# A change to a kernel

A Trainium2 kernel in Tile. Each change is traced through the code before it is run; then its result is given, and at the end why.

## The inputs

From the reference program:

~~~python
D_MODEL = 1024
BATCH = 1
SEQ = 256
DEPTH = 2
GRID_W = 64
CTX_LEN = 256
N_GROUPS = 4
GROUP_W = D_MODEL // 4
MIX_W = 4 * GROUP_W
SUB_W = GROUP_W // N_GROUPS
CHUNK = 128
POOL_WINDOWS = (2, 4, 8, 16)
MLA_HEADS = 4
QK_NOPE = 64
QK_ROPE = 32
V_HEAD = 64
QK_HEAD = QK_NOPE + QK_ROPE
Q_LORA = 3 * D_MODEL // 16
KV_LORA = D_MODEL // 8
ROPE_BASE = 10000.0
Q_BLOCK = 128
D_FF = 7 * D_MODEL // 2
N_EXPERTS = 8
TOP_K = 2
N_ADA = 6
EPS = 1e-6
N_DENSE = (DEPTH + 1) // 2
N_MOE = DEPTH // 2
OFF_A = 0
OFF_B = OFF_A + 2 * GROUP_W
OFF_CQ = OFF_B + GROUP_W
OFF_CKV = OFF_CQ + Q_LORA
OFF_CKR = OFF_CKV + KV_LORA
OFF_D = OFF_CKR + QK_ROPE
IN_W = OFF_D + GROUP_W
kernel_name = 'hybrid_parallel_groups_dit_block'
_drawn_inputs = setup_inputs
def setup_inputs(seed: int = 0) -> dict:
    key = jax.random.key(seed)
    ks = iter(jax.random.split(key, 40))
    def nrm(shape, scale):
        return jax.random.normal(next(ks), shape, jnp.float32) * scale
    def gain(shape, noise=0.02):
        return 1.0 + nrm(shape, noise)
    D = D_MODEL
    return {
        'x': nrm((BATCH, SEQ, D), 1.0),
        'c': nrm((BATCH, D), 1.0),
        'ctx': nrm((BATCH, CTX_LEN, D), 1.0),
        'c_ctx': nrm((D,), 1.0),
        'ada_w': nrm((DEPTH, D, N_ADA * D), 0.5 * D ** -0.5),
        'ada_b': nrm((DEPTH, N_ADA * D), 0.02),
        'norm1_g': gain((DEPTH, D)),
        'w_in': nrm((DEPTH, D, IN_W), D ** -0.5),
        'gmlp_norm_g': gain((DEPTH, GROUP_W)),
        'spatial_w': nrm((DEPTH, N_GROUPS, CHUNK, CHUNK), CHUNK ** -0.5),
        'spatial_b': gain((DEPTH, N_GROUPS, CHUNK)),
        'pool_w': nrm((DEPTH, N_GROUPS, SUB_W, SUB_W), SUB_W ** -0.5),
        'pool_scale': gain((DEPTH, GROUP_W), 0.1),
        'q_norm_g': gain((DEPTH, Q_LORA)),
        'w_uq': nrm((DEPTH, Q_LORA, MLA_HEADS * QK_HEAD), Q_LORA ** -0.5),
        'kv_norm_g': gain((DEPTH, KV_LORA)),
        'w_ukv': nrm((DEPTH, KV_LORA, MLA_HEADS * (QK_NOPE + V_HEAD)), KV_LORA ** -0.5),
        'qk_q_g': gain((DEPTH, QK_HEAD)),
        'qk_k_g': gain((DEPTH, QK_HEAD)),
        'fourier_w': nrm((DEPTH, GROUP_W, GROUP_W), GROUP_W ** -0.5),
        'w_out': nrm((DEPTH, MIX_W, D), MIX_W ** -0.5),
        'norm2_g': gain((DEPTH, D)),
        'ffn_w_gate': nrm((N_DENSE, D, D_FF), D ** -0.5),
        'ffn_w_up': nrm((N_DENSE, D, D_FF), D ** -0.5),
        'ffn_w_down': nrm((N_DENSE, D_FF, D), D_FF ** -0.5),
        'router_w': nrm((N_MOE, D, N_EXPERTS), D ** -0.5),
        'moe_w_gate': nrm((N_MOE, N_EXPERTS, D, D_FF), D ** -0.5),
        'moe_w_up': nrm((N_MOE, N_EXPERTS, D, D_FF), D ** -0.5),
        'moe_w_down': nrm((N_MOE, N_EXPERTS, D_FF, D), D_FF ** -0.5),
    }
def setup_inputs(seed=0):
    import zlib
    import numpy as np
    out = dict(_drawn_inputs(seed))
    spreads = {}
    factors = {'ctx': 5.045,
     'norm1_g': 4.306,
     'gmlp_norm_g': 8.0,
     'spatial_b': 8.0,
     'pool_scale': 2.672,
     'q_norm_g': 8.0,
     'kv_norm_g': 8.0,
     'qk_q_g': 8.0,
     'qk_k_g': 8.0,
     'norm2_g': 3.465}
    for name, (base, spread) in spreads.items():
        noise = np.random.default_rng([zlib.crc32(name.encode()), seed]).standard_normal(out[name].shape)
        drawn = base * np.exp(spread * noise) if base else spread * noise
        out[name] = jnp.asarray(drawn.astype(out[name].dtype))
    for name, factor in factors.items():
        out[name] = (out[name] * factor).astype(out[name].dtype)
    return out
~~~

## The kernel

This version passes the check below. Parts that the changes do not touch are left out, as marked.

~~~python
from contextlib import ExitStack
import numpy as np
import concourse.bass as bass
import concourse.bacc as bacc
import concourse.tile as tile
from concourse import mybir
from concourse.bass_utils import run_bass_kernel_spmd
F32 = mybir.dt.float32
F32R = mybir.dt.float32r
I32 = mybir.dt.int32
AF = mybir.ActivationFunctionType
ALU = mybir.AluOpType
AX = mybir.AxisListType
PSUM = bass.MemoryType.PSUM
D = 1024
T = 256
# ... lines 17 to 24 left out
for _n, _w in (("ident", 128), ("ones", 1), ("sel", 8), ("neghalf", 8), ("tri", 128), ("iota", 128), ("iota64", 128),
# ... lines 26 to 31 left out
for _n, _w in (("n1g", 8), ("n2g", 8), ("adab", 48), ("gmlp", 2), ("pscale", 2), ("qg", 2), ("kvg", 1)):
# ... lines 33 to 42 left out
def _consts():
# ... lines 44 to 46 left out
    put("ident", np.eye(128))
# ... lines 48 to 54 left out
    put("cs256", np.concatenate([np.cos(ang[:, 0::2]), np.sin(ang[:, 0::2]), np.cos(ang[:, 1::2]),
# ... lines 56 to 65 left out
    cosf = np.stack([cos, cos], axis=2).reshape(2, 128, 32)
    sinf = np.stack([-sin, sin], axis=2).reshape(2, 128, 32)
    put("cos", cosf.transpose(1, 0, 2).reshape(128, 64))
    put("sin", sinf.transpose(1, 0, 2).reshape(128, 64))
# ... lines 70 to 75 left out
    put("invc", ic.transpose(1, 0, 2).reshape(128, 512))
    e = np.arange(8)
    put("lt8", (e[None, :] < e[:, None]).astype(np.float32).reshape(1, 64))
    put("neghalf", -0.5)
    return c
def _pt(v):
    return v.reshape(-1, 128).T
def _layout(i):
    a = {}
    a["cst"] = _consts()
    a["cT"] = np.stack([_pt(i["c"][0]), _pt(i["c_ctx"])], axis=2).reshape(128, 16)
    tok = np.concatenate([i["x"][0], i["ctx"][0]], axis=0)
    a["xT"] = tok.reshape(2, 256, 8, 128).transpose(0, 3, 2, 1).reshape(2, 128, 2048)
    for l in range(2):
# ... lines 90 to 97 left out
        ps("adab", _pt(i["ada_b"][l]))
# ... lines 99 to 104 left out
        kv = i["w_ukv"][l].reshape(128, 4, 2, 64).transpose(0, 2, 1, 3).reshape(128, 512)
# ... lines 106 to 110 left out
        pb("ws", i["spatial_w"][l].transpose(2, 0, 1).reshape(128, 512))
        bs = np.repeat(i["spatial_b"][l].reshape(2, 2, 1, 128), 64, axis=2).reshape(2, 128, 128)
        pb("bs", bs.transpose(1, 0, 2).reshape(128, 256))
# ... lines 114 to 117 left out
        pb("wp", wp.reshape(128, 256))
        pb("wf", i["fourier_w"][l].reshape(2, 128, 256).transpose(1, 0, 2).reshape(128, 512))
        if l == 1:
            pb("rw", i["router_w"][0].reshape(8, 128, 8).transpose(1, 0, 2).reshape(128, 64))
# ... lines 122 to 126 left out
        cat = np.concatenate(cols, axis=1)
        wi = np.empty((5, 128, 2048), np.float32)
        cat = cat.reshape(8, 128, 5, 256)
        for u in range(5):
            c5 = cat[:, :, u]
            if u < 3:
                wi[u] = c5.reshape(8, 128, 2, 128).transpose(1, 2, 0, 3).reshape(128, 2048)
            else:
                wi[u] = c5.transpose(1, 0, 2).reshape(128, 2048)
        a[f"win{l}"] = wi
        a[f"wcq{l}"] = w[:, 768:896].reshape(8, 128, 128).transpose(1, 0, 2).reshape(128, 1024)
        w = i["w_out"][l]
        if l == 0:
            w = w.reshape(8, 128, 4, 2, 128).transpose(2, 1, 3, 0, 4)
# ... lines 141 to 147 stand in the diff
        o = np.empty((n, NCH, 3, 128, 2048), np.float32)
        if fm:
            for q, w in enumerate((g, u)):
                w = w.reshape(n, 8, 128, NCH, 2, 128).transpose(0, 3, 2, 4, 1, 5)
                o[:, :, q] = w.reshape(n, NCH, 128, 2048)
        else:
            w = np.stack([g, u]).reshape(2, n, 2, 4, 128, NCH, 256).transpose(1, 5, 2, 4, 3, 0, 6)
            o[:, :, :2] = w.reshape(n, NCH, 2, 128, 2048)
        o[:, :, 2] = d.reshape(n, NCH, 2, 128, 1024).transpose(0, 1, 3, 2, 4).reshape(n, NCH, 128, 2048)
        return o.reshape(n * NCH * 3, 128, 2048)
# ... lines 158 to 160 left out
def build(tc, I, out):
    nc = tc.nc
    V, S, G, PE = nc.vector, nc.scalar, nc.gpsimd, nc.tensor
# ... lines 164 to 168 left out
    per, per_close = pool("per", bufs=1, side="left")
    sm, sm_close = pool("sm", bufs=4, side="left")
    wps = []
    turns = {"raw": 0, "split": 0, "unit": 0}
    def weights(name, nraw, nw):
        wps.append((*pool(name, bufs=2, side="left"), nraw, nw))
# ... lines 175 to 184 left out
    def raw_unit(src, n=2048):
        turns["unit"] += 1
        i = turns["unit"] % (len(more) + sum(w[2] for w in wps))
        if i < len(more):
            r = more[i]()
            if isinstance(r, list):
                for k, h in enumerate(r):
                    nc.sync.dma_start(h, src[:, k * 1024:k * 1024 + 1024])
                return r
        else:
            wp, bufs = ring("raw")
            r = wp.tile([128, n], F32, tag="raw", bufs=bufs, name="raw")
        newest[:] = [nc.sync.dma_start(r, src).ins]
        return r
    def split(r):
        wp, bufs = ring("split")
        hi = wp.tile([128, 1024], F32R, tag="wh", bufs=bufs, name="wh")
        S.activation(hi, r, AF.Copy)
        lo = wp.tile([128, 1024], F32R, tag="wl", bufs=bufs, name="wl")
        V.tensor_tensor(out=lo, in0=r, in1=hi.bitcast(F32), op=ALU.subtract)
        return hi, lo
    def halves(src, n=2048):
        r = raw_unit(src, n)
        return [split(h) for h in (r if isinstance(r, list) else [r[:, a:a + 1024] for a in range(0, n, 1024)])]
    def mm3(o, wh, wl, rh, rl, start, stop, **kw):
        PE.matmul(o, wh, rh, start=start, stop=False, **kw)
        PE.matmul(o, wh, rl, start=False, stop=False, **kw)
        PE.matmul(o, wl, rh, start=False, stop=stop, **kw)
    def hilo(hi, lo, src):
        S.activation(hi, src, AF.Copy)
        V.tensor_tensor(out=lo, in0=src, in1=hi.bitcast(F32), op=ALU.subtract)
# ... lines 216 to 222 left out
    prb = [None, None]
    early = CST["tri"][0]
    nc.sync.dma_start(cT, I["cT"])
    nc.sync.dma_start(cst[:, :early], I["cst"][:, :early])
    nc.sync.dma_start(prs[0], I["prs0"])
    def load_prb(l):
        prb[l] = per.tile([128, NPRB], F32, tag="prb", name=f"prb{l}")
        nc.sync.dma_start(prb[l], I[f"prb{l}"])
    def ps_(l, n, a=0, w=1):
        return prs[l][:, PRS[n][0] + a:PRS[n][0] + a + w]
    def pb_(l, n):
        return prb[l][:, PRB[n][0]:PRB[n][1]]
    ident = C("ident")
    ones = C("ones")
    ada = [per.tile([128, 48, 2], F32, name=f"ada{l}") for l in range(2)]
    c32 = per.tile([128, 8, 32], F32, name="c32")
    V.memset(c32, 0.0)
    S.activation(c32[:, :, 0:2], cT, AF.Silu)
    def adav(l, j, kt, s):
        return ada[l][:, j * 8 + kt, s:s + 1]
# ... lines 243 to 245 left out
    def temps(name, **bufs):
        nonlocal tp_close, tq_close
        if tp_close is not None:
            tp_close()
            tq_close()
        tq, tq_close = pool(name + "q", bufs=1, side="right")
        tm, tp_close = pool(name, bufs=1, side="right")
        NB.update(bufs)
        tp.update({k: tq if k in ("t1", "t2") else tm for k in bufs})
    def t8(name, dt=F32R, shape=(128, 8, 256)):
        return a8.tile(list(shape), dt, tag="a8", name=name)
    def tt(tag, name, shape, dt=F32):
        return tp[tag].tile(list(shape), dt, tag=tag, bufs=NB[tag], name=name)
    def t4(name, shape=(128, 4, 256)):
        return tt("t4", name, shape)
    def t3(name):
        return tt("t3", name, (128, 2, 4, 96))
    def t2(name, shape=(128, 2, 256), dt=F32):
        return tt("t2", name, shape, dt)
    def t1(name, shape=(128, 256)):
        return tt("t1", name, shape)
    def ta(name, shape=(128, 256)):
        return tt("ta", name, shape)
# ... lines 269 to 302 stand in the diff
        r = sm.tile([128, 8], F32, tag="rs", bufs=12, name="rs")
        G.tensor_tensor(out=r[:, :n], in0=ms[:, :n], in1=C("neghalf", 0, n), op=ALU.pow)
        return r
    def stats(*ss):
        n = len(ss)
        ps = PS()
        for kt in range(8):
            j = kt % 4
            for i, s in enumerate(ss):
                sq = t1("sq")
                S.activation(sq, xs[s][:, kt], AF.Square)
                PE.matmul(ps[32 * j:32 * j + 32, i * 256:i * 256 + 256], ones.to_broadcast([128, 32]), sq, start=kt < 4 and i == 0,
                          stop=kt >= 4 and i == n - 1, tile_position=(0, 32 * j), skip_group_check=True)
        sb = t2("ssb", (128, 512))
        S.activation(sb[:, :n * 256], ps[:, :n * 256], AF.Copy)
        pt = PS()
        for t in range(2 * n):
            PE.matmul(pt[:, t:t + 1], sb[:, t * 128:t * 128 + 128], C("sel", 0, 1), start=True, stop=True)
        r = rstd(pt[:, :2 * n], 2 * n, D)
        R = []
        for i in range(n):
            pr = PS()
            for t in range(2):
                PE.transpose(pr[:, t * 128:t * 128 + 128], r[:, 2 * i + t:2 * i + t + 1].to_broadcast([128, 128]), ident)
            R.append(tt("R", "R", (128, 256)))
            S.activation(R[i], pr[:, :256], AF.Copy)
        return R if n > 1 else R[0]
    def modulate(l, n, jsh, jsc, s, R, kts, hi, lo=None):
        a, w = kts[0], len(kts)
        g = sm.tile([128, 8], F32, tag="gs", bufs=6, name="gs")
        V.scalar_tensor_tensor(g[:, :w], ada[l][:, jsc * 8 + a:jsc * 8 + a + w, s], 1.0, ps_(l, n, a, w), op0=ALU.add,
                               op1=ALU.mult)
        for i, kt in enumerate(kts):
            t_ = t1("nm")
            V.scalar_tensor_tensor(t_, xs[s][:, kt], g[:, i:i + 1], R, op0=ALU.mult, op1=ALU.mult)
            sh = adav(l, jsh, kt, s)
            S.activation(hi[:, kt], t_, AF.Identity, bias=sh)
            if lo is not None:
                V.scalar_tensor_tensor(lo[:, kt], t_, sh, hi[:, kt].bitcast(F32), op0=ALU.add, op1=ALU.subtract)
    ALL = list(range(8))
    def fm(w, xhl, n=256, kts=range(8), ps=None):
        ps = PW() if ps is None else ps
        last = len(xhl) - 1
# ... lines 346 to 351 left out
    def tm(ws, xhl):
        pss = [PW() for _ in xhl]
# ... lines 354 to 365 left out
    def kv_in(l, st, ps_ckv, ps_g1, c0):
        st.ckvg = ta("ckvg")
        S.activation(st.ckvg, ps_ckv[:, c0:c0 + 256], AF.Copy, scale=ps_(l, "kvg"))
        sq = ta("ckvs")
        S.activation(sq, ps_ckv[:, c0:c0 + 256], AF.Square)
        st.g1 = ta("g1")
        V.tensor_copy(st.g1[64:96], ps_g1[64:96, c0:c0 + 256])
        ss = PS()
# ... lines 374 to 376 left out
        kp = PS()
        st.k = t3("k")
        for t in range(2):
            PE.transpose(kp[:, 32 * t:32 * t + 32], st.g1[64:96, t * 128:t * 128 + 128], ident[64:96, 64:96])
        for t in range(2):
            V.tensor_copy(st.k[:, t, :, 64:96], kp[:, None, 32 * t:32 * t + 32].to_broadcast([128, 4, 32]))
    def q_in1(l, st, ps_g1, c0):
        st.cq1s = ta("cq1s", (64, 256))
        S.activation(st.cq1s, ps_g1[:64, c0:c0 + 256], AF.Square)
        st.cq1g = ta("cq1g", (64, 256))
        V.tensor_scalar(st.cq1g, ps_g1[:64, c0:c0 + 256], ps_(l, "qg", 1)[:64], None, op0=ALU.mult)
    def q_in0(l, st, ps_cq, c0):
        sq = ta("cq0s")
        S.activation(sq, ps_cq[:, c0:c0 + 256], AF.Square)
        st.cq0g = ta("cq0g")
        S.activation(st.cq0g, ps_cq[:, c0:c0 + 256], AF.Copy, scale=ps_(l, "qg", 0))
        ss = PS()
# ... lines 394 to 397 left out
    def headnorm(z, g, rope):
        zf = z.rearrange("p t h d -> p (t h) d")
        sq = t3("hsq").rearrange("p t h d -> p (t h) d")
        S.activation(sq, zf, AF.Square)
        ss = sm.tile([128, 8], F32, tag="hss", name="hss")
        V.tensor_reduce(out=ss, in_=sq, axis=AX.X, op=ALU.add)
        r = rstd(ss, 8, 96)
        V.tensor_tensor(out=zf, in0=zf, in1=r[:, :, None].to_broadcast([128, 8, 96]), op=ALU.mult)
        V.tensor_tensor(out=zf, in0=zf, in1=g[:, None, :].to_broadcast([128, 8, 96]), op=ALU.mult)
        if rope:
            for t in range(2):
# ... lines 409 to 413 left out
                w = ta("rp", (128, 4, 32))
                w4 = w.rearrange("p h (a b f) -> p h a b f", a=2, b=2)
                for b in range(2):
                    V.tensor_tensor(out=w4[:, :, :, b, :], in0=z4[:, :, :, 1 - b, :],
                                    in1=s4[:, None, :, b, :].to_broadcast([128, 4, 2, 8]), op=ALU.mult)
                V.tensor_tensor(out=zr, in0=zr, in1=co[:, None, :].to_broadcast([128, 4, 32]), op=ALU.mult)
                V.tensor_tensor(out=zr, in0=zr, in1=w, op=ALU.add)
    def head_t(z, name, scale=1.0):
        dst = t4(name, (96, 4, 256))
        for h2 in range(2):
            ps = PS()
            pv = ps.rearrange("p (h t) -> p h t", h=2)
            for h in range(2):
                for t in range(2):
                    PE.transpose(pv[:96, h, t * 128:t * 128 + 128], z[:, t, 2 * h2 + h, :], ident)
            S.activation(dst[:, 2 * h2:2 * h2 + 2, :], pv[:96], AF.Copy, scale=scale)
        return dst
    def kv_up(l, st, rope):
        r, k = st.kr, st.k
        st.v = tt("v", "v", (128, 2, 256))
        for t in range(2):
            ps = PS()
            PE.matmul(ps, st.ckvg[:, t * 128:t * 128 + 128], pb_(l, "wukv"), start=True, stop=True)
            S.activation(k[:, t, :, :64], ps[:, :256].rearrange("p (h d) -> p h d", h=4), AF.Copy,
# ... lines 438 to 441 left out
    def q_up(l, st, rope):
        r = st.qr
        q = t3("q")
        for t in range(2):
            ps = PS()
            PE.matmul(ps[:, :384], st.cq0g[:, t * 128:t * 128 + 128], pb_(l, "wuq0"), start=True, stop=False)
            PE.matmul(ps[:, :384], st.cq1g[:, t * 128:t * 128 + 128], pb_(l, "wuq1")[:64], start=False, stop=True)
            S.activation(q[:, t].rearrange("p h d -> p (h d)"), ps[:, :384], AF.Copy, scale=r[:, t:t + 1])
        headnorm(q, pb_(l, "gq"), rope)
        st.qT = head_t(q, "qT", SCALE)
    def attend(st, keys):
        nk = 2 * len(keys)
        pts = {}
        def soft(h, t):
            sc = PSC()
            for i, ks in enumerate(keys):
                PE.matmul(sc[:, i * 256:i * 256 + 256], st.qT[:, h, t * 128:t * 128 + 128], ks.kT[:, h, :],
                          start=True, stop=True)
            m = sm.tile([128, 6], F32, tag="mx", bufs=6, name="mx")
            V.tensor_reduce(out=m[:, 0:1], in_=sc[:, :nk * 128], axis=AX.X, op=ALU.max, negate=True)
            p = tb("p")
            S.activation(p[:, :nk * 128], sc[:, :nk * 128], AF.Exp, bias=m[:, 0:1], accum_out=m[:, 1:2])
            V.reciprocal(m[:, 2:3], m[:, 1:2])
            V.tensor_scalar(p[:, :nk * 128], p[:, :nk * 128], m[:, 2:3], None, op0=ALU.mult)
            tr = PTR()
            for k in range(nk):
                PE.transpose(tr[:, k * 128:k * 128 + 128], p[:, k * 128:k * 128 + 128], ident)
            pts[h] = tb("pt", (128, 4, 128))
            S.activation(pts[h][:, :nk], tr.rearrange("p (k q) -> p k q", k=4)[:, :nk], AF.Copy)
        def soft2(pr, t):
            sc = PSC()
            for j in range(2):
                PE.matmul(sc[:, j * 256:j * 256 + 256], st.qT[:, 2 * pr + j, t * 128:t * 128 + 128],
                          keys[0].kT[:, 2 * pr + j, :], start=True, stop=True)
            m = sm.tile([128, 6], F32, tag="mx", bufs=6, name="mx")
            V.tensor_reduce(out=m[:, 0:2], in_=sc.rearrange("p (j k) -> p j k", j=2), axis=AX.X, op=ALU.max,
                            negate=True)
            p = tb("p")
            for j in range(2):
                a = slice(j * 256, j * 256 + 256)
                S.activation(p[:, a], sc[:, a], AF.Exp, bias=m[:, j:j + 1], accum_out=m[:, 2 + j:3 + j])
            V.reciprocal(m[:, 4:6], m[:, 2:4])
            p2 = p.rearrange("p (j k) -> p j k", j=2)
            V.tensor_tensor(out=p2, in0=p2, in1=m[:, 4:6, None].to_broadcast([128, 2, 256]), op=ALU.mult)
            tr = PTR()
            for k in range(4):
                PE.transpose(tr[:, k * 128:k * 128 + 128], p[:, k * 128:k * 128 + 128], ident)
            pt = tb("pt", (128, 4, 128))
            S.activation(pt.rearrange("p k q -> p (k q)"), tr, AF.Copy)
# ... lines 491 to 503 left out
        for pr in range(2):
            for t in range(2):
                if nk == 2:
                    steps.append(lambda pr=pr, t=t: (soft2(pr, t), mix(pr, t)))
                    continue
                steps.append(lambda pr=pr, t=t: soft(2 * pr, t))
                steps.append(lambda pr=pr, t=t: (soft(2 * pr + 1, t), mix(pr, t)))
# ... lines 511 to 527 left out
    def gate_mix(l, st):
        ss = sm.tile([128, 2], F32, tag="vss", name="vss")
        for t in range(2):
            S.activation(t1("vsq"), st.va[:, t], AF.Square, accum_out=ss[:, t:t + 1])
# ... lines 532 to 536 left out
        for b in range(2):
            ps = PS()
# ... lines 539 to 543 left out
            y = t1("ya", (128, 2, 128))
            V.scalar_tensor_tensor(y, ps[:, :256].rearrange("p (t c) -> p t c", t=2), ps_(l, "gmlp", b),
                                   bs[:, b, None, :].to_broadcast([128, 2, 128]), op0=ALU.mult, op1=ALU.add)
# ... lines 547 to 549 left out
    def pool_mix(l, st):
        z = st.z
        inv = C("invc").rearrange("p (b t) -> p b t", b=2)
        s2 = t2("s2", (128, 2, 272))
        s4 = t2("s4", (128, 2, 272))
        s8 = s2[:, 1]
        V.tensor_tensor(out=s2[:, :, 1:272], in0=z[:, :, 0:271], in1=z[:, :, 1:272], op=ALU.add)
        V.tensor_tensor(out=s4[:, :, 2:271], in0=s2[:, :, 1:270], in1=s2[:, :, 3:272], op=ALU.add)
        d = t2("df")
        V.tensor_tensor(out=d[:64, 0], in0=s2[:64, 0, 8:264], in1=inv[:64, 0], op=ALU.mult)
        V.tensor_tensor(out=d[64:, 0], in0=s4[64:, 0, 8:264], in1=inv[64:, 0], op=ALU.mult)
        V.tensor_tensor(out=s8[:, 4:269], in0=s4[:, 1, 2:267], in1=s4[:, 1, 6:271], op=ALU.add)
        V.tensor_tensor(out=d[64:, 1], in0=s8[64:, 4:260], in1=s8[64:, 12:268], op=ALU.add)
        V.tensor_tensor(out=d[64:, 1], in0=d[64:, 1], in1=inv[64:, 1], op=ALU.mult)
        V.tensor_tensor(out=d[:64, 1], in0=s8[:64, 8:264], in1=inv[:64, 1], op=ALU.mult)
        V.tensor_tensor(out=d, in0=d, in1=z[:, :, 8:264], op=ALU.subtract)
        wpl = pb_(l, "wp").rearrange("p (b d) -> p b d", b=2)
        for b in range(2):
            ps = PS()
            PE.matmul(ps[:, :256], wpl[:, b, :], d[:, b], start=True, stop=True)
            sc = ps_(l, "pscale", b)
            S.activation(st.mh[:, 2 + b], ps[:, :256], AF.Copy, scale=sc)
            V.scalar_tensor_tensor(st.ml[:, 2 + b], ps[:, :256], sc, st.mh[:, 2 + b].bitcast(F32), op0=ALU.mult,
                                   op1=ALU.subtract)
    def fourier_in(st, pz):
        zd = st.zd = t2("zd")
        z0 = t1("z0")
        S.activation(z0, pz[:, :256], AF.Copy)
        V.tensor_tensor(out=zd[:, 0], in0=z0, in1=pz[:, 256:], op=ALU.add)
        V.tensor_tensor(out=zd[:, 1], in0=z0, in1=pz[:, 256:], op=ALU.subtract)
    def fourier_mix(l, st):
        cs = C("cs256").rearrange("p (t f) -> p t f", t=2)
        y = t2("fy")
        for b in range(2):
            ps = PS()
            for t in range(2):
                PE.matmul(ps[:, t * 256:t * 256 + 256], st.zd[:, t, b * 128:b * 128 + 128], cs[:, t, :], start=True, stop=True)
            a = t2("fa", (128, 2, 128, 2))
            S.activation(a, ps.rearrange("p (r c j) -> p c j r", r=2, c=2), AF.Copy)
            p2 = PS()
# ... lines 590 to 593 left out
        for b in range(2):
            ps = PS()
# ... lines 596 to 598 left out
    def wout(l, s, st):
        def step(u):
            for m, w in enumerate(halves(I[f"wout{l}"][u])):
                d = 2 * u + m
                ps = PW()
# ... lines 604 to 607 left out
                V.scalar_tensor_tensor(x, ps[:, :256], adav(l, 2, d, s), x, op0=ALU.mult, op1=ALU.add)
        return [lambda u=u: step(u) for u in range(4)]
    KORD = [6, 7, 0, 1, 2, 3, 4, 5]
    def u_out(st, b, ps, c0):
        if b == 0:
            st.u = t2("u")
        S.activation(st.u[:, b], ps[:, c0:c0 + 256], AF.Gelu_apprx_tanh)
    def v_out(st, ps):
        st.va = t2("va")
        S.activation(st.va.rearrange("p t f -> p (t f)"), ps, AF.Gelu_apprx_tanh)
    def z_out(st, b, ps, c0):
        if b == 0:
            st.z = t2("z", (128, 2, 272))
            V.memset(st.z[:, :, 0:8], 0.0)
            V.memset(st.z[:, :, 264:272], 0.0)
        V.tensor_copy(st.z[:, b, 8:264], ps[:, c0:c0 + 256])
    def new_mix(st):
        st.mh, st.ml = t8("mh"), t8("ml")
    NPRE = 3
    temps("tp0", t4=3, t3=3, t2=8, t1=4, ta=6, tb=3, v=2, R=2)
    TB = lambda name, shape: tt("tb", name, shape)
    weights("w0", 3, 3)
    pb, pb_close = pool("pb", bufs=2, space=PSUM)
    pq, pq_close = pool("pq0", bufs=1, space=PSUM)
    PB = lambda: pb.tile([128, 512], F32, tag="b", name="b")
    turn = [0]
    def PS():
        turn[0] += 1
        return PB() if turn[0] % 5 > 2 else pq.tile([128, 512], F32, tag="b0", bufs=3, name="b0")
    PSC = PTR = lambda: PS()
    PW = lambda: pq.tile([128, 512], F32, tag="w", bufs=3, name="w")
    x_, c_ = St(), St()
    for s in (0, 1):
        nc.sync.dma_start(xs[s], I["xT"][s])
    big = lambda: [t8("adaw", F32, (128, 2048))]
    adaw[0] = ada0_load(0, big())
    adaw[4] = ada0_load(4, big())
    rw0 = t8("rw0", F32, (128, 2048))
    nc.sync.dma_start(rw0, I["win0"][0])
    adaw[1] = ada0_load(1, [t4("adaw", (128, 1024)) for _ in range(2)])
    for u in (5, 2, 6):
        adaw[u] = ada0_load(u)
    adaw[3] = ada0_load(3, [t2("adaw", (128, 512)) for _ in range(4)])
    adaw[7] = ada0_load(7, [tt(k, "adaw", (128, 512)) for k in ("v", "v", "tb", "tb")])
    R = stats(0, 1)
    ada0_unit(0)
    ada0_unit(4)
    xhl = [(t8("xh0"), t8("xl0")), (t8("xh1"), t8("xl1"))]
    for a in range(4):
        if a:
            with tc.high_priority():
                ada0_unit(a)
                ada0_unit(4 + a)
        for s in (1, 0):
            modulate(0, "n1g", 0, 1, s, R[s], [2 * a, 2 * a + 1], *xhl[s])
        if a == 0:
            ws = [split(rw0[:, 0:1024]), split(rw0[:, 1024:2048])]
            pckv, pg1 = PW(), PW()
        fm(ws[0], xhl, kts=[2 * a, 2 * a + 1], ps=pckv)
        fm(ws[1], xhl, kts=[2 * a, 2 * a + 1], ps=pg1)
    nc.sync.dma_start(cst[:, early:], I["cst"][:, early:])
    load_prb(0)
    def w0_u():
        for b, w in enumerate(halves(I["win0"][1])):
# ... lines 672 to 674 left out
    def w0_v():
        pv = tm(halves(I["win0"][3]), xhl)
        v_out(x_, pv[0])
        v_out(c_, pv[1])
    def w0_z():
        pz = [fm(w, xhl) for w in halves(I["win0"][2])]
# ... lines 681 to 683 left out
    def w0_d():
        pd = tm(halves(I["win0"][4]), xhl)
        fourier_in(x_, pd[0])
        fourier_in(c_, pd[1])
    kv_in(0, c_, pckv, pg1, 256)
    kv_in(0, x_, pckv, pg1, 0)
    kv_up(0, c_, False)
    for st, c0 in ((x_, 0), (c_, 256)):
        q_in1(0, st, pg1, c0)
    pcq = fm(halves(I["wcq0"], 1024)[0], xhl)
    kv_up(0, x_, True)
# ... lines 695 to 703 stand in the diff
    new_mix(c_)
    w_ = wout(0, 0, x_)
    merge([lambda: fourier_mix(0, c_), w_[0], lambda: gate_mix(0, c_)] + w_[1:] + [lambda: pool_mix(0, c_)],
          attend(c_, [c_]))
    fhl = (t8("fh"), t8("fl"))
    modulate(0, "n2g", 3, 4, 0, stats(0), ALL, *fhl)
    for f in wout(0, 1, c_):
        f()
    PS = PB
    pq_close()
    temps("tp1", t4=3, t3=2, t2=6, t1=3, ta=5, v=2, R=1)
    rx, rx_close = pool("rx", bufs=1, side="left")
    def ada_raw(src):
        r = rx.tile([128, 2048], F32, tag="rx", bufs=1, name="rx")
        nc.sync.dma_start(r, src)
        return r
    nc.sync.dma_start(prs[1], I["prs1"])
# ... lines 721 to 745 stand in the diff
        def down(c, hh, hl):
            for m, wd in enumerate(halves(I["ffn"][3 * c + 2])):
                for d in range(8):
                    a = slice(d * 128, d * 128 + 128)
                    o = acc[d // 2][:, (d % 2) * 256:(d % 2) * 256 + 256]
                    last = c == NCH - 1 and m == 1
                    first = c == 0 and m == 0 and d % 2 == 0
                    mm3(o, wd[0][:, a], wd[1][:, a], hh[m], hl[m], first, last and d % 2 == 1,
                        skip_group_check=True)
        prev = None
        for c in range(NCH):
            for f in extra.get(c, []):
                f()
            rg = raw_unit(I["ffn"][3 * c])
            ru = raw_unit(I["ffn"][3 * c + 1])
            hh, hl = [], []
            for m in range(2):
# ... lines 763 to 771 left out
                hh.append(fp.tile([128, 256], F32R, tag="hh", bufs=3, name="hh"))
                hl.append(fp.tile([128, 256], F32R, tag="hl", bufs=3, name="hl"))
                hilo(hh[m], hl[m], g)
            if c:
                down(c - 1, *prev)
            prev = (hh, hl)
        down(NCH - 1, *prev)
        for d in range(8):
            x = xs[s][:, d]
            V.scalar_tensor_tensor(x, acc[d // 2][:, (d % 2) * 256:(d % 2) * 256 + 256], adav(0, 5, d, s), x,
                                   op0=ALU.mult, op1=ALU.add)
    fc = []
    def norm2_c():
        fc.extend((t8("fh"), t8("fl")))
# ... lines 786 to 794 stand in the diff
    load_prb(1)
    x1, c1 = St(), St()
    xhl = []
    def l1_norm():
        xhl.append((t8("xh"), t8("xl")))
        modulate(1, "n1g", 0, 1, 0, stats(0), ALL, *xhl[0])
    def l1_kv():
        new_mix(x1)
        ws = halves(I["win1"][0])
        pckv, pg1 = fm(ws[0], xhl), fm(ws[1], xhl)
# ... lines 805 to 807 left out
    def l1_q():
        pcq = fm(halves(I["wcq1"], 1024)[0], xhl)
        q_in0(1, x1, pcq, 0)
        q_up(1, x1, True)
    def l1_f():
        fourier_in(x1, tm(halves(I["win1"][4]), xhl)[0])
        fourier_mix(1, x1)
    def l1_u():
        for b, w in enumerate(halves(I["win1"][1])):
            u_out(x1, b, fm(w, xhl), 0)
    def l1_v():
        v_out(x1, tm(halves(I["win1"][3]), xhl)[0])
        gate_mix(1, x1)
    def l1_z():
        for b, w in enumerate(halves(I["win1"][2])):
# ... lines 823 to 825 left out
    for c, f in ((0, l1_norm), (3, l1_kv), (4, l1_q)):
        ex1[c].append(f)
    for u in range(8, 24):
        ex1[u - 10 if u > 11 else u - 8].append(lambda u=u: ada1_unit(u))
# ... lines 830 to 835 left out
    TB = lambda name, shape: te.tile(list(shape), F32, tag="tb", name=name)
# ... lines 837 to 840 left out
    def PS():
        turn[0] += 1
        return PSC() if turn[0] % 2 else PTR()
    chain = PS
# ... lines 845 to 849 left out
    PW = fill
    def filler(f):
        def run():
            nonlocal PS
            PS = fill
            f()
            PS = chain
        return run
    chl = [tuple(t8(n, F32R, (128, 8, 258)) for n in ("xh", "xl"))]
    ch, cl = chl[0]
    gc = sm.tile([128, 8], F32, tag="gc", bufs=1, name="gc")
    V.scalar_tensor_tensor(gc, ada[1][:, 8:16, 1], 1.0, ps_(1, "n1g", 0, 8), op0=ALU.add, op1=ALU.mult)
    hilo(ch[:, :, 256:258], cl[:, :, 256:258], ada[1][:, 0:8, 1:2].to_broadcast([128, 8, 2]))
    for kt in range(8):
        g = gc[:, kt:kt + 1]
        S.activation(ch[:, kt, :256], xs[1][:, kt], AF.Copy, scale=g)
# ... lines 866 to 869 left out
    ws = halves(I["win1"][0])
    PW = chain
    pg1, pckv = fm(ws[1], chl, 258), fm(ws[0], chl, 258)
    PW = fill
    cc = [t1("cc") for _ in range(2)]
    for b, (ps, a, z) in enumerate(((pckv, 0, 128), (pg1, 64, 96))):
        V.tensor_tensor(out=cc[b][a:z], in0=ps[a:z, :256], in1=Rc[a:z], op=ALU.mult)
        V.tensor_scalar(cc[b][a:z], cc[b][a:z], ps[a:z, 256:257], None, op0=ALU.add)
# ... lines 878 to 883 left out
    def wout1(u, m, kt):
        if not wacc:
            wacc.extend(pq.tile([128, 512], F32, tag=f"acc{i}", name=f"acc{i}") for i in range(4))
        if m == 0:
            wraw[u] = raw_unit(I["wout1"][u])
# ... lines 889 to 893 left out
    def masks(gm, slots, numbers="iota"):
# ... lines 895 to 898 left out
    g2 = sm.tile([128, 8], F32, tag="g2", bufs=1, name="g2")
    V.scalar_tensor_tensor(g2, ada[1][:, 32:40, 0], 1.0, ps_(1, "n2g", 0, 8), op0=ALU.add, op1=ALU.mult)
    rw = pb_(1, "rw").rearrange("p (k e) -> p k e", k=8)
    V.tensor_tensor(out=c32[:, :, 0:8], in0=rw, in1=g2[:, :, None].to_broadcast([128, 8, 8]), op=ALU.mult)
    ps = fill()
    for kt in range(8):
        PE.matmul(ps[:, 0:8], adav(1, 3, kt, 0).to_broadcast([128, 128]), rw[:, kt], start=kt == 0, stop=kt == 7)
    shl = sm.tile([128, 8], F32, tag="shl", bufs=1, name="shl")
    V.tensor_copy(shl, ps[:, 0:8])
    spares = [t8("spare", F32, (128, 2048)) for _ in range(NPRE)]
# ... lines 909 to 912 left out
    for i in range(NPRE + 1):
        first[i] = old() if i == 2 else spares[i - (i > 2)]
        nc.sync.dma_start(first[i], I["moe"][i])
# ... lines 916 to 919 left out
    PW = PS
# ... lines 921 to 924 left out
    hT = t8("hT", F32)
    NHT = 4
    ps = PS()
    for d in range(8):
        x = xs[0][:, d]
        xlast = V.scalar_tensor_tensor(x, wacc[d // 2][:, (d % 2) * 256:(d % 2) * 256 + 256], adav(1, 2, d, 0), x,
                                       op0=ALU.mult, op1=ALU.add).ins
        sq = t1("sq")
# ... lines 933 to 937 left out
        PE.matmul(o[:, :256], ones.to_broadcast([128, 32]), sq, start=d < 4, stop=False, tile_position=(0, 32 * j),
                  skip_group_check=True)
        PE.matmul(o[:, 256:], c32[:, d, :], x, start=False, stop=d >= 4, tile_position=(0, 32 * j),
                  skip_group_check=True)
    sb = t2("ssb", (128, 512))
    sbi = S.activation(sb, ps, AF.Copy).ins
    ps = PS()
    for t in range(2):
        PE.matmul(ps[:, t:t + 1], sb[:, t * 128:t * 128 + 128], C("sel", 0, 1), start=True, stop=True)
    R = rstd(ps[:, :2], 2, D)
    pt = PS()
    for t in range(2):
        PE.matmul(pt[:, t * 8:8 + t * 8], sb[:, 256 + t * 128:384 + t * 128], C("sel"), start=True, stop=True)
    with tc.issue_after(sbi):
        for d in range(NHT, 8):
            S.activation(hT[:, d], xs[0][:, d], AF.Copy, scale=g2[:, d:d + 1])
    rt = sm.tile([128, 2, 16], F32, bufs=1, name="rt")
    L = sm.tile([128, 2, 8], F32, tag="L", bufs=1, name="L")
    for t in range(2):
        V.scalar_tensor_tensor(L[:, t], pt[:, t * 8:8 + t * 8], R[:, t:t + 1], shl, op0=ALU.mult, op1=ALU.add)
    la = L[:, :, None, :].to_broadcast([128, 2, 8, 8])
    lb = L[:, :, :, None].to_broadcast([128, 2, 8, 8])
    gt = t1("gt", (128, 2, 8, 8))
    eq = t1("eq", (128, 2, 8, 8))
    V.tensor_tensor(out=gt, in0=la, in1=lb, op=ALU.is_gt)
    V.tensor_tensor(out=eq, in0=la, in1=lb, op=ALU.is_equal)
    lt8 = C("lt8").rearrange("p (e j) -> p e j", e=8)
    V.tensor_tensor(out=eq, in0=eq, in1=lt8[:, None].to_broadcast([128, 2, 8, 8]), op=ALU.mult)
    V.tensor_tensor(out=gt, in0=gt, in1=eq, op=ALU.add)
    gate, slot = rt[:, :, 0:8], rt[:, :, 8:16]
    sel = sm.tile([128, 2, 8], F32, tag="sel", bufs=1, name="sel")
    selr = sm.tile([128, 2, 8], F32, tag="selr", bufs=1, name="selr")
    V.tensor_reduce(out=sel, in_=gt, axis=AX.X, op=ALU.add)
    V.tensor_scalar(selr, sel, 1.5, None, op0=ALU.is_lt)
    pp = PS()
    PE.matmul(pp[:, 0:16], C("tri"), selr.rearrange("p t e -> p (t e)"), start=True, stop=False)
    PE.matmul(pp[:, 8:16], ones.to_broadcast([128, 128]), selr[:, 0], start=False, stop=True)
    V.tensor_scalar(slot, selr, -1e4, 1e4, op0=ALU.mult, op1=ALU.add)
    V.tensor_tensor(out=slot, in0=slot, in1=pp[:, :16].rearrange("p (t e) -> p t e", t=2), op=ALU.add)
    gm0 = t2("gm", (128, 2, 1, 128))
    last_mask = masks(gm0, [[slot[:, t, 0:1] for t in range(2)]])
    ht = t8("ht", F32, (128, 2, 1024))
    for t in range(2):
        for k4 in range(2):
            ps = fill()
            for k in range(4):
                PE.transpose(ps[:, k * 128:k * 128 + 128], hT[:, k4 * 4 + k, t * 128:t * 128 + 128], ident)
            a = slice(k4 * 512, k4 * 512 + 512)
            if k4:
                V.tensor_scalar(ht[:, t, a], ps, R[:, t:t + 1], None, op0=ALU.mult)
            else:
                S.activation(ht[:, t, a], ps, AF.Copy, scale=R[:, t:t + 1])
    NR = NE - 1
    cap = sm.tile([128, 8], F32, tag="cap", bufs=1, name="cap")
    slr = sm.tile([128, 4, NR], F32, tag="slr", bufs=1, name="slr")
    cnti = sm.tile([128, 2], I32, tag="cnti", bufs=1, name="cnti")
    ordi = sm.tile([128, NR], I32, tag="ordi", bufs=1, name="ordi")
    with tc.issue_after(last_mask):
        mxl = sm.tile([128, 2, 4], F32, tag="mxl", bufs=1, name="mxl")
        V.tensor_reduce(out=mxl[:, :, 0], in_=L, axis=AX.X, op=ALU.max)
        V.tensor_tensor(out=L, in0=L, in1=mxl[:, :, 0:1].to_broadcast([128, 2, 8]), op=ALU.subtract)
        S.activation(gate, L, AF.Exp)
        V.tensor_tensor(out=gate, in0=gate, in1=selr, op=ALU.mult)
        V.tensor_reduce(out=mxl[:, :, 1], in_=gate, axis=AX.X, op=ALU.add)
        V.reciprocal(mxl[:, :, 2], mxl[:, :, 1])
        V.tensor_tensor(out=gate, in0=gate, in1=mxl[:, :, 2:3].to_broadcast([128, 2, 8]), op=ALU.mult)
        cnt = sm.tile([128, 8], F32, tag="cnt", bufs=1, name="cnt")
        pp = PS()
        for t in range(2):
            PE.matmul(pp[:, 0:8], ones.to_broadcast([128, 128]), selr[:, t], start=t == 0, stop=t == 1)
        V.tensor_copy(cnt, pp[:, 0:8])
        r3 = [128, NR, NR]
        ca = cnt[:, None, 1:8].to_broadcast(r3)
        cb = cnt[:, 1:8, None].to_broadcast(r3)
        rg = t1("rg", tuple(r3))
        re_ = t1("rq", tuple(r3))
        V.tensor_tensor(out=rg, in0=ca, in1=cb, op=ALU.is_gt)
        V.tensor_tensor(out=re_, in0=ca, in1=cb, op=ALU.is_equal)
        V.tensor_tensor(out=re_, in0=re_, in1=lt8[:, 1:8, 1:8], op=ALU.mult)
        V.tensor_tensor(out=rg, in0=rg, in1=re_, op=ALU.add)
        rk = sm.tile([128, NR], F32, tag="rk", bufs=1, name="rk")
        V.tensor_reduce(out=rk, in_=rg, axis=AX.X, op=ALU.add)
        pm = t1("pm", tuple(r3))
        V.tensor_tensor(out=pm, in0=rk[:, None, :].to_broadcast(r3), in1=C("iota", 0, NR)[:, :, None].to_broadcast(r3),
                        op=ALU.is_equal)
        V.tensor_tensor(out=rg, in0=pm, in1=C("iota", 1, 8)[:, None, :].to_broadcast(r3), op=ALU.mult)
        V.tensor_reduce(out=rk, in_=rg, axis=AX.X, op=ALU.add)
        V.tensor_copy(ordi, rk)
        r4 = [128, 4, NR, NR]
        pg = t1("pg", tuple(r4))
        V.tensor_tensor(out=pg, in0=rt.rearrange("p t (a e) -> p (t a) e", a=2)[:, :, None, 1:8].to_broadcast(r4),
                        in1=pm[:, None].to_broadcast(r4), op=ALU.mult)
        V.tensor_reduce(out=slr, in_=pg, axis=AX.X, op=ALU.add)
        V.memset(cap[:, 0:1], 128.0)
        V.tensor_scalar(cap[:, 1:8], pm[:, 0], 64.0, 64.0, op0=ALU.mult, op1=ALU.add)
        V.tensor_tensor(out=cnt, in0=cnt, in1=cap, op=ALU.subtract)
        cmx = sm.tile([128, 2], F32, tag="cmx", bufs=1, name="cmx")
        V.tensor_reduce(out=cmx[:, 0:1], in_=cnt, axis=AX.X, op=ALU.max)
        V.tensor_scalar(cnti[:, 0:1], cmx[:, 0:1], 512.0, None, op0=ALU.add)
# ... lines 1037 to 1040 left out
    def PS():
        turn[0] += 1
        return pq.tile([128, 512], F32, tag="tr", bufs=2, name="b") if turn[0] % 2 else pq.tile([128, 512], F32, tag="b", name="b")
    def slots_of(st, gm, gates):
        st.gT = gp.tile([128, 256], F32R, tag="gT", name="gT")
        st.g = sm.tile([128, 1], F32, tag="sg", bufs=8, name="sg")
        ps = PS()
        for t in range(2):
            PE.transpose(ps[:, t * 128:t * 128 + 128], gm[t], ident)
        for t in range(2):
            PE.matmul(ps[:, 256:257], gm[t], gates[t], start=t == 0, stop=t == 1)
        S.activation(st.gT, ps[:, :256], AF.Copy)
# ... lines 1053 to 1057 left out
    def prep_full(slots, gates, gm=None):
        st = St()
        if gm is None:
            gm = t2("gm", (128, 2, 1, 128))
            masks(gm, [slots])
        gm = [gm[:, t, 0] for t in range(2)]
        e = t8("ef", F32R, (128, 2, 8, 128))
        for k4 in range(2):
            ps = PS()
            gather(gm, range(4 * k4, 4 * k4 + 4), ps, 128)
            for k in range(4):
                kt = 4 * k4 + k
                sh = adav(1, 3, kt, 0)
                S.activation(e[:, 0, kt], ps[:, k * 128:k * 128 + 128], AF.Identity, bias=sh)
                V.scalar_tensor_tensor(e[:, 1, kt], ps[:, k * 128:k * 128 + 128], sh, e[:, 0, kt].bitcast(F32), op0=ALU.add,
# ... lines 1073 to 1076 left out
    def prep_small(ranks):
        n = len(ranks)
        gm = t8("gms", F32, (128, 2, n, 128))
        masks(gm, [[slr[:, 2 * t + 1, r:r + 1] for t in range(2)] for r in ranks], "iota64")
        es = t8("es", F32, (128, 8, n, 64))
        for kt in range(8):
            ps = PS()
# ... lines 1084 to 1088 left out
        for i, r in enumerate(ranks):
# ... lines 1090 to 1092 left out
            sts.append(st)
# ... lines 1094 to 1096 left out
    def unit_at(e, u):
        if isinstance(e, int):
            return I["moe"][e * NCH * 3 + u]
        return I["moe"][bass.ds(e * (NCH * 3) + u, 1)].rearrange("a p f -> p (a f)")
    def split_unit(e, u):
        if isinstance(e, int) and e == 0 and u in first:
            r = first[u]
            ws = []
            for a in (0, 1024):
                nsplit[0] += 1
                with ExitStack() as st:
# ... lines 1108 to 1110 left out
                    ws.append(split(r[:, a:a + 1024]))
            return ws
        return halves(unit_at(e, u))
    def full(st, e):
        yd = []
        def down(c, g):
# ... lines 1117 to 1119 left out
            for m in range(2):
                PE.transpose(pt[:, m * 128:m * 128 + 128], g[:, m * 128:m * 128 + 128], ident)
            hhl = t2("hhl", (128, 2, 256), F32R)
# ... lines 1123 to 1130 left out
        def chunk(c):
# ... lines 1132 to 1139 left out
            g = t1("sg")
# ... lines 1141 to 1144 left out
            prev.append(g)
            if c == NCH - 1:
                down(c, prev.pop())
                st.y = t8("y", F32R, (128, 2, 1024))
                for q in range(2):
                    a = slice(q * 512, q * 512 + 512)
                    S.activation(st.y[:, 0, a], yd[q], AF.Copy, scale=st.g)
# ... lines 1152 to 1155 left out
    def add_to(d, ps):
        x = xs[0][:, d]
        V.scalar_tensor_tensor(x, ps, adav(1, 5, d, 0), x, op0=ALU.mult, op1=ALU.add)
    def scatter_full(st):
        for d2 in range(4):
            ps = PS()
# ... lines 1162 to 1168 left out
    def small(st, e, last=False):
        yd = []
        def down(c, g):
            if not yd:
                yd.append(pq.tile([128, 512], F32, tag="ys", name="ys"))
            pt = pq.tile([128, 512], F32, tag="tr", bufs=2, name="tr")
            for m in range(2):
                PE.transpose(pt[:, m * 64:m * 64 + 64], g[64:, m * 128:m * 128 + 128], ident[64:, 64:])
            h = t1("hs", (128, 128))
            V.tensor_copy(h, pt[:, :128])
            r = raw_unit(unit_at(e, c * 3 + 2))
            rs = r if isinstance(r, list) else [r[:, 0:1024], r[:, 1024:2048]]
# ... lines 1181 to 1185 left out
        def chunk(c):
            ps = pq.tile([128, 512], F32, tag="gu", bufs=2, name="gu")
            for hf in range(2):
                r = raw_unit(unit_at(e, c * 3 + hf))
                rs = r if isinstance(r, list) else [r[:, 0:1024], r[:, 1024:2048]]
# ... lines 1191 to 1278 left out
def kernel(**inputs):
# ... lines 1280 to 1282 left out
    I = {}
    for k, a in arrays.items():
        I[k] = nc.dram_tensor(f"in_{k}", a.shape, F32, kind="ExternalInput").ap()
# ... lines 1286 to 1291 left out
~~~

## The check

Each version is built for the chip and then run in the instruction-level simulator with its race detector on. The run must end, and the outputs must be finite and agree with the reference within bounds. A version can fail by a data race, a semaphore race, a deadlock, NaN or inf, wrong values, a read of memory that it has not written, or a refusal by the build. The simulator fills memory that was never written with NaN and refuses most reads of bytes that still belong to an earlier tile. Tile gives a tile its slot at its first write; tiles of one tag take their slots in the order in which the code first writes them, while other ready work may be reordered; a deadlock over slots is found when the kernel is built.

## Change 1, to the kernel above

~~~diff
--- before.py
+++ after.py
@@ -141,7 +141,9 @@
         else:
             w = w.reshape(4, 2, 128, 1024)[[3, 0, 1, 2]].transpose(0, 2, 1, 3)
         a[f"wout{l}"] = w.reshape(4, 128, 2048)
-    a["ada0"] = i["ada_w"][0].reshape(8, 128, 24, 256).transpose(2, 1, 0, 3).reshape(24, 128, 2048)
+    a["ada0"] = np.concatenate(
+        [i["ada_w"][0][:, :2048].reshape(8, 128, 8, 256).transpose(2, 1, 0, 3).reshape(8, 128, 2048),
+         i["ada_w"][0][:, 2048:].T.reshape(16, 2, 128, 1024).transpose(0, 2, 1, 3).reshape(16, 128, 2048)])
     a["ada1"] = i["ada_w"][1].T.reshape(24, 2, 128, 1024).transpose(0, 2, 1, 3).reshape(24, 128, 2048)
     def units(g, u, d, fm):
         n = g.shape[0]
@@ -269,34 +271,38 @@
     def tb(name, shape=(128, 512)):
         return TB(name, shape)
     adaw = {}
-    aw = None
     def ada0_load(u, tiles=None):
         if tiles is None:
-            if u < 20:
-                tiles = [raw_unit(I["ada0"][u])] if u < 8 or u % 2 else [aw]
-            else:
-                tiles = [ada_raw(I["ada0"][u])]
-            load = u > 7 and u < 20 and u % 2 == 0
+            tiles = [raw_unit(I["ada0"][u])]
         else:
-            load = True
-        n = 2048 // len(tiles)
-        if load:
+            n = 2048 // len(tiles)
             for i, t in enumerate(tiles):
                 nc.sync.dma_start(t, I["ada0"][u][:, i * n:i * n + n])
+        n = 2048 // len(tiles)
         return [t[:, a:a + 256] for t in tiles for a in range(0, n, 256)]
     def ada0_unit(u):
-        r = adaw[u] if u in adaw else ada0_load(u)
-        ps = PS() if u < 8 else PW()
+        r = adaw[u]
+        ps = PS()
         for kt in range(8):
             j = kt % 4
             PE.matmul(ps[32 * j:32 * j + 32, :256], c32[:, kt, :], r[kt],
                       start=kt < 4, stop=kt >= 4, tile_position=(0, 32 * j))
-        sb = (ta if u < 8 else t1)("adasb")
+        sb = ta("adasb")
         S.activation(sb, ps[:, :256], AF.Copy)
         for m in range(2):
             PE.matmul(ps[:, 256 + 2 * m:258 + 2 * m], sb[:, m * 128:m * 128 + 128], C("sel", 0, 2), start=True, stop=True)
         V.tensor_tensor(out=ada[0][:, 2 * u:2 * u + 2, :], in0=ps[:, 256:260].rearrange("p (m i) -> p m i", m=2),
                         in1=ps_(0, "adab", 2 * u, 2)[:, :, None].to_broadcast([128, 2, 2]), op=ALU.add)
+    def ada_cols(l, u, src, n):
+        r = src.rearrange("p (m k) -> p m k", m=2)
+        e = V if l == 0 else V
+        for m in range(2):
+            for i in range(n):
+                j = r[:, m] if i == n - 1 else t4("junk", (128, 1024))
+                e.scalar_tensor_tensor(j, r[:, m], 1.0, cb[:, i], op0=ALU.mult, op1=ALU.mult,
+                                       accum_out=ada[l][:, 2 * u + m, i:i + 1])
+        a = ada[l][:, 2 * u:2 * u + 2, :n]
+        e.tensor_tensor(out=a, in0=a, in1=ps_(l, "adab", 2 * u, 2)[:, :, None].to_broadcast([128, 2, n]), op=ALU.add)
     def rstd(ss, n, dim):
         ms = sm.tile([128, 8], F32, tag="ms", name="ms")
         V.tensor_scalar(ms[:, :n], ss, 1.0 / dim, EPS, op0=ALU.mult, op1=ALU.add)
@@ -695,9 +701,15 @@
     q_in0(0, x_, pcq, 0)
     q_in0(0, c_, pcq, 256)
     q_up(0, x_, True)
-    aw = t8("aw", F32, (128, 2048))
+    cb = t8("cb", F32, (128, 2, 1024))
+    for i in range(2):
+        for k4 in range(2):
+            ps = PS()
+            for k in range(4):
+                PE.transpose(ps[:, k * 128:k * 128 + 128], c32[:, k4 * 4 + k, i:i + 1].to_broadcast([128, 128]), ident)
+            S.activation(cb[:, i, k4 * 512:k4 * 512 + 512], ps, AF.Copy)
     new_mix(x_)
-    ada0s = lambda *us: lambda: [ada0_unit(u) for u in us]
+    ada0s = lambda *us: lambda: [ada_cols(0, u, raw_unit(I["ada0"][u]), 2) for u in us]
     merge(pri(1000, attend(x_, [x_, c_])),
           [ada0s(8, 9), w0_v, w0_u, ada0s(10, 11), lambda: gate_mix(0, x_), w0_z, w0_d, lambda: fourier_mix(0, x_),
            ada0s(12, 13), ada0s(16, 17, 18, 19), lambda: q_up(0, c_, False), ada0s(14, 15), lambda: pool_mix(0, x_)])
@@ -721,25 +733,8 @@
     pq, pq_close = pool("pq1", bufs=1, space=PSUM)
     PW = lambda: pq.tile([128, 512], F32, tag="gu", bufs=2, name="gu")
     fp, fp_close = pool("fp", bufs=2, side="right")
-    cb = t8("cb", F32, (128, 2, 1024))
-    def cast_c():
-        for i in range(2):
-            for k4 in range(2):
-                ps = PS()
-                for k in range(4):
-                    PE.transpose(ps[:, k * 128:k * 128 + 128],
-                                 c32[:, k4 * 4 + k, i:i + 1].to_broadcast([128, 128]), ident)
-                S.activation(cb[:, i, k4 * 512:k4 * 512 + 512], ps, AF.Copy)
     def ada1_unit(u):
-        r = (raw_unit if u > 14 else ada_raw)(I["ada1"][u]).rearrange("p (m k) -> p m k", m=2)
-        n = 2 if u < 8 else 1
-        for m in range(2):
-            for i in range(n):
-                j = r[:, m] if n == 1 else t4("junk", (128, 1024))
-                V.scalar_tensor_tensor(j, r[:, m], 1.0, cb[:, i], op0=ALU.mult, op1=ALU.mult,
-                                       accum_out=ada[1][:, 2 * u + m, i:i + 1])
-        a = ada[1][:, 2 * u:2 * u + 2, :n]
-        V.tensor_tensor(out=a, in0=a, in1=ps_(1, "adab", 2 * u, 2)[:, :, None].to_broadcast([128, 2, n]), op=ALU.add)
+        ada_cols(1, u, (raw_unit if u > 14 else ada_raw)(I["ada1"][u]), 2 if u < 8 else 1)
     def ffn(s, fhl, extra):
         fh, fl = fhl
         acc = [pq.tile([128, 512], F32, tag=f"acc{i}", name=f"acc{i}") for i in range(4)]
@@ -786,9 +781,8 @@
         modulate(0, "n2g", 3, 4, 1, stats(1), ALL, *fc)
     ex0 = {c: [] for c in range(NCH)}
     ex0[1] += pri(100, [norm2_c])
-    ex0[0].append(cast_c)
     for u in range(4):
-        ex0[3 + u].append(lambda u=u: ada0_unit(20 + u))
+        ex0[3 + u].append(lambda u=u: ada_cols(0, 20 + u, ada_raw(I["ada0"][20 + u]), 2))
     for u in range(8):
         ex0[3 + u].append(lambda u=u: ada1_unit(u))
     ffn(0, fhl, ex0)
~~~

### Trace

1. The diff, hunk by hunk.
- `_layout`: `ada0` units 0–7 keep the matmul layout; units 8–23 take the transposed layout of `ada1`, shape [16, 128, 2048].
- `ada0_load`/`ada0_unit`: `aw` and the branches for u ≥ 8 go; `ada0_unit` reads `adaw[u]`, uses `PS()` and tag `ta`.
- New `ada_cols`: VectorE `scalar_tensor_tensor` with `accum_out` into `ada[l]`, reads `cb`, takes `junk` of tag `t4`, in place on `r` for the last `i`.
- Layer 0: `aw` (tag `a8`) is replaced by `cb` (tag `a8`), filled by four `PS()` tiles, 16 transposes and four ScalarE copies. `ada0s` calls `ada_cols(0, u, raw_unit(...), 2)`.
- The late `cb` and `cast_c` go; `ada1_unit` calls `ada_cols`.
- `ex0`: units 20–23 go through `ada_raw` (tag `rx`, bufs 1) and `ada_cols`.

2. Layout. `ada_w[0][:, 2048:]` is [1024, 4096]; its transpose reshaped to (16, 2, 128, 1024) puts output column 2048 + u'·256 + m·128 + p at (u', m, p). After `transpose(0, 2, 1, 3)` unit u = u' + 8 holds, on partition p at m·1024 + k, weight [k, 256u + 128m + p]. The target `ada[l][:, 2 * u + m, i]` stands for column (2u + m)·128 + p, the same number. Unit 8, m = 0 gives 2048 + p; unit 23, m = 1 gives 6016 + p, ending at 6143. Units 0–7 reproduce the old expression on the first 2048 columns. The indices agree.

3. `ada0_unit` callers. Is every key in `adaw`? The calls are 0, 4, then `a` and `4 + a` for a = 1..3. The loads set 0, 4, 1, 5, 2, 6, 3, 7. For u = 5, 2, 6, `raw_unit` returns one tile, so n = 2048 and eight slices of 256 result, as before. All eight keys exist.

4. Contents of `cb`. `c32` is cleared by `V.memset(c32, 0.0)` and columns 0:2 are written by the `Silu` activation at the start. The transpose of `c32[:, kt, i:i + 1]` broadcast to [128, 128] puts silu(c_i)[kt·128 + j] at column j on every partition. Trip i = 0, k4 = 0 fills `cb[:, 0, 0:512]`; trip i = 1, k4 = 1 fills `cb[:, 1, 512:1024]`. Each `ps` is one bank of 512 fp32, and transposes that only overwrite need no shared accumulation. The overwrite `c32[:, :, 0:8]` stands much later in layer 1. The name `cb` is bound in `build` before `merge` runs `ada0s`. The rebinding `cb = cnt[:, 1:8, None]...` follows the last `ada1_unit`. All 2048 columns are written before the first read.

5. In-place form. For n = 2, m = 0: i = 0 writes `junk` and reads `r[:, 0]`; i = 1 overwrites `r[:, 0]` after that read, on the same engine, with Tile tracking the write after the read. For m = 1 the other half is untouched until its own i = 1. Output and input overlap exactly, not in part, and an op with two tensor inputs has no two-port mode per the Trainium skill, "VectorE: DVE Perf Modes". All operands are SBUF from partition 0. The bias add reads `ada[l][:, 2u:2u+2, :n]`, all four entries written by the accumulations. Values hold.

6. Can `raw_unit` hand a list to `src.rearrange`? Only when `i < len(more)`. The filling of `more` is left out. The old code passed odd units 9–19 through `tiles = [raw_unit(...)]` and sliced `t[:, a:a + 256]`, which requires a tile at this stage. `turns["unit"]` advances six more times, which changes nothing while `more` is empty, and its consumers handle lists. No fault from printed lines.

7. Tag `t4` in `tp0`. `temps("tp0", t4=3, ...)` gives three slots. Size: `junk` is 1024 fp32, 4096 bytes, equal to (4, 256), so no growth. The holders, in code order:
- two `adaw` halves for unit 1, released after `ada0_unit(1)`;
- `kv_up(0, c_, False)`: c_.kT, `kv_up(0, x_, True)`: x_.kT. The line that makes `kT` is left out, but `attend` reads `ks.kT[:, h, :]` as the transposed head layout, and the printed producer of that layout is `head_t` with `dst = t4(name, (96, 4, 256))`;
- `q_up(0, x_, True)`: `st.qT = head_t(q, "qT", SCALE)`, x_.qT.
With both `kT` in `t4`, all three slots are live when `attend(x_, [x_, c_])` begins, and its score matmuls read `st.qT[:, h, ...]` and both `ks.kT` until step h = 3, t = 1.

8. The new request. `ada0s(8, 9)` is first in the filler list, and its first instruction writes `t4("junk", ...)`. That is a fourth `t4` tile. The old code made no `t4` request here; its fourth was c_.qT in `q_up(0, c_, False)`, eleventh in the list. The earliest release is x_.qT or x_.kT, after the score matmuls of the last `soft`. So `junk` for unit 8 gets no slot until all eight `soft` steps have issued their scores.

9. Does anything in `attend` depend on unit 8 finishing? The raw tile of unit 8 (tag `raw`, three slots by `weights("w0", 3, 3)`) is read by the blocked instruction. Unit 9 takes a second slot and is blocked the same way. `w0_v` and `w0_u` rotate through the third. `ada0s(10, 11)` then takes the third slot with unit 10, whose `junk` stands behind those of 8 and 9; unit 11 has no slot. Raw tiles are first written in code order, so `w0_z` and `w0_d` cannot load either.

10. Back to `attend`. `PSC = PTR = lambda: PS()`, so `soft` shares tags `b` and `b0` with the fillers, first written in code order. `fourier_mix(0, x_)` takes `ps = PS()` and its matmul reads `st.zd`, written by `fourier_in` in `w0_d`. The body of `merge` is left out; it interleaves 8 or more attend steps with 13 fillers, and `fourier_mix` is filler 8. Any `soft` written after it takes `sc = PSC()` and `tr` from the same two tags; `fourier_mix` draws at least five `PS()` tiles, covering both. The chain: last `sc` needs the earlier `ps` of `fourier_mix` written, which needs `zd`, which needs the raw load of `win0[4]`, which needs a `raw` slot, held by units 8–10, which need `junk`, which needs the last `sc` matmuls. The cycle closes if one `soft` follows filler 8 in code order, as an even interleave gives.

11. Remaining places. `cb` now lives in `a8` from layer 0 through `ex1`, where `aw` died at unit 18; between there and the old `cb` one more slot is held, alongside both `mh`/`ml` pairs and `fhl`. The size of `a8` is left out, so this count cannot be formed. In `tp1`, units 20–23 alternate with `ada1_unit` on the single `rx` slot, each released by its own bias-independent reads; `junk` there competes with no layer-0 `kT`. Readers `adav(0, 5, d, s)` come after chunk 6. The removed `PW()` uses only free PSUM.

12. Weighing. Indices, first writes and operands close in steps 2–6. The slot cycle of steps 7–10 over `t4`, `raw` and the `PS()` tags holds on every schedule once the code order is fixed, and a slot deadlock is met at build, before any simulation. The longer life of `cb` is a second possible source of the same class. The doubt lies in the unseen `merge` and `kT` lines. The forecast is a deadlock found when the kernel is built.

Verdict before the run: it deadlocks (chance of passing: 27 in 100).

### Result

The version deadlocked.

~~~text
DeadlockException: Deadlock detected!
Tile prb1_5249 (needed by I-5250, InstDMACopy from kernel.py::232) is waiting for a slot of tag 'prb' of pool 'per' (bufs=1); all of that tag's slots are held by prb0_500.
Tile raw_1068 (needed by I-1069, InstDMACopy from kernel.py::199) is waiting for a slot of tag 'raw' (without tag= or offset=, a tile's tag is its name) of pool 'w0' (bufs=3); all of that tag's slots are held by raw_1059, raw_788, raw_797.
Tile junk_790 (needed by I-791, InstTensorScalarPtr from kernel.py::302) is waiting for a slot of tag 't4' of pool 'tp0' (bufs=3); all of that tag's slots are held by kT_559, kT_664, qT_732.
If the tiles on a line above must be live at the same time, raise bufs= for their tag or give some of them another tag.
  line 1281, in kernel: with tile.TileContext(nc, schedule_with_timeline_sim=True) as tc:
~~~

## Trying a fix

Steps 7 to 9 found it: `junk_790` needs one of the three `t4` slots, held by `kT_559`, `kT_664` and `qT_732`; `raw_1068` waits behind blocked units. The repair needs scratch of 4096 bytes from a tag whose holders all end earlier in code, such as `wh`.

~~~diff
--- before.py
+++ after.py
@@ -299,5 +299,10 @@
         for m in range(2):
             for i in range(n):
-                j = r[:, m] if i == n - 1 else t4("junk", (128, 1024))
+                if i == n - 1:
+                    j = r[:, m]
+                elif l == 0 and u < 20:
+                    j = wps[0][0].tile([128, 1024], F32, tag="wh", bufs=wps[0][3], name="junk")
+                else:
+                    j = t4("junk", (128, 1024))
                 e.scalar_tensor_tensor(j, r[:, m], 1.0, cb[:, i], op0=ALU.mult, op1=ALU.mult,
                                        accum_out=ada[l][:, 2 * u + m, i:i + 1])
@@ -705,5 +710,5 @@
     for i in range(2):
         for k4 in range(2):
-            ps = PS()
+            ps = PW()
             for k in range(4):
                 PE.transpose(ps[:, k * 128:k * 128 + 128], c32[:, k4 * 4 + k, i:i + 1].to_broadcast([128, 128]), ident)
~~~

Each `wh` tile before a filler has its last use earlier in code, so `junk` waits on nothing in the remaining attention, and no slot grows. Taking `PW()` for `cb` spares four `PS()` turns, so the `b` and `b0` order under `c_.qT` stays as in the passing kernel. Risks: the longer life of `cb` in `a8`, and the six extra `raw_unit` turns. A pass is likelier than not. Chance of passing: 77 in 100.

The patched version passed the check.

Together with the message, the run bears out that `junk` in `t4` was the fault, and it shows that the longer life of `cb` in `a8` fits; the patched version was not run on a chip. The patch cures the fault for the check: `junk` really leaves `t4` for units 8 to 19. The move of the `cb` fill to `PW()` was not tested alone, so its need is unproven. A tag of its own for `junk` would be another place, at the cost of space.

## Why change 1 failed

The rule is the check's: a tile gets its slot at its first write, and the tiles of one tag are first written in code order. A request between the steps of `attend` cannot be served while all slots of its tag are held. It is harmless if the uses that release a slot can run without waiting on the blocked instruction, whether they stand earlier or later in the code. For `junk`, the releasing uses were the remaining score matmuls of `attend`, and they could not run.

Before the change, `junk` was taken only under `tp1`, after layer-0 attention, and units 8 to 19 needed no scratch of that tag.

The message does not name the edge that leads back to `attend`. It is likely the shared `PS()` tags, as step 10 argues. The `prb` line is likely downstream.

On a chip. The build stops while the instructions are being ordered, so no program exists and nothing reaches a chip.

The trace in hindsight. The forecast was right. Steps 7 and 8 decided it by counting a fourth `t4` tile against three live ones; step 9 matched the `raw` line of the message. Step 8 is loose in calling the `junk` write the first instruction of `ada0s(8, 9)`: the `raw_unit` load is issued before it.

Step 11 is false in "`aw` died at unit 18": the filler list runs `ada0s(14, 15)` after `ada0s(16, 17, 18, 19)`, so the last unit to use `aw` was 14. Its suspicion of a second slot fault from the long life of `cb` is not borne out: the patched version keeps that life and passes.

Step 7 inferred from a left-out line that both `kT` tiles are `t4`; the message confirms it. Step 10 rested on the left-out `merge`; the deadlock shows that a cycle closes, but not by which edge. Step 6 rested on the unseen `more`; the patched version keeps the six extra `raw_unit` calls and passes.

To carry over. When a helper that allocates a scratch tile is moved into another phase, count that tag's live holders at the new call site against its `bufs`. If none is free, follow what the blocked instruction itself holds, here `raw` slots, back to the readers that must finish to release the tag.
